# A change to a kernel

A Trainium2 kernel in raw Bass. Each change is traced through the code before it is run; then its result is given, and at the end why.

## The inputs

From the reference program:

~~~python
D_MODEL = 1024
BATCH = 1
SEQ = 256
DEPTH = 2
CTX_LEN = 256
GRID_W = 64
HEAD_DIM = 64
ATTN_WIDTH = D_MODEL // 2
SGU_WIDTH = D_MODEL // 4
FOURIER_WIDTH = D_MODEL // 4
MIX_WIDTH = ATTN_WIDTH + SGU_WIDTH + FOURIER_WIDTH
N_Q_HEADS = ATTN_WIDTH // HEAD_DIM
N_KV_HEADS = N_Q_HEADS // 4
KV_WIDTH = N_KV_HEADS * HEAD_DIM
SGU_HEAD_DIM = 64
N_SGU_HEADS = SGU_WIDTH // SGU_HEAD_DIM
FOURIER_GROUP_DIM = 64
N_FOURIER_GROUPS = FOURIER_WIDTH // FOURIER_GROUP_DIM
IN_WIDTH = ATTN_WIDTH + 2 * KV_WIDTH + 2 * SGU_WIDTH + FOURIER_WIDTH
Q_END = ATTN_WIDTH
K_END = Q_END + KV_WIDTH
V_END = K_END + KV_WIDTH
U_END = V_END + SGU_WIDTH
G_END = U_END + SGU_WIDTH
WINDOW = 128
BLOCK = 128
CHUNK = 128
D_FF = 4 * D_MODEL
ROPE_THETA = 10000.0
EPS = 1e-6
NEG_INF = -1e30
DEPTH_2 = 1
PLE_DIM = 256
LRU_WIDTH = D_MODEL
LRU_BLOCKS = 8
LRU_BLOCK = LRU_WIDTH // LRU_BLOCKS
CONV_WIDTH = 4
LRU_C = 8.0
LRU_A_MIN = 0.9
LRU_A_MAX = 0.999
GLA_HEADS = 4
GLA_RANK = 16
GLA_TAU = 16.0
def setup_inputs(seed=0):
    out = dict(first_inputs(seed))
    for name, value in second_inputs(seed + 1).items():
        if name != "x":
            out[name + "_2"] = value
    return out
def setup_inputs(seed=0):
    import zlib
    import numpy as np
    out = dict(_drawn_inputs(seed))
    spreads = {}
    factors = {'sink': 8.0,
     'b_sgu': 7.235,
     'g_sgu': 36.945,
     'ln2_g_2': 8.696,
     'ln2_b_2': 8.138,
     'w_ple_gate_2': 23.648,
     'b_ple_gate_2': 200.0,
     'p_2': 5.972,
     'w_ple_2': 5.931}
    for name, (base, spread) in spreads.items():
        noise = np.random.default_rng([zlib.crc32(name.encode()), seed]).standard_normal(out[name].shape)
        drawn = base * np.exp(spread * noise) if base else spread * noise
        out[name] = __import__('jax').numpy.asarray(drawn.astype(out[name].dtype))
    for name, factor in factors.items():
        out[name] = (out[name] * factor).astype(out[name].dtype)
    return out
~~~

## The kernel

This version passes the check below. Parts that the changes do not touch are left out, as marked.

~~~python
import math
from contextlib import ExitStack
import numpy as np
import concourse.bass as bass
from concourse import mybir
from concourse.alu_op_type import AluOpType as ALU
F32 = mybir.dt.float32
ACT = mybir.ActivationFunctionType
AX = mybir.AxisListType
NEXP = 32
CW = 4096
X, C = 0, 1
# ... lines 13 to 26 left out
        at, table = 0, {}
# ... lines 28 to 36 left out
        self.n, self.m, self.at, self.pool, self.turn, self.shut = [0] * 8, [0] * 8, {}, list(pool), 0, set()
# ... lines 38 to 44 left out
        self.at[key] = (b, self.n[b], self.m[b])
# ... lines 46 to 50 left out
        self.at[key] = (b, self.n[b], self.m[b])
# ... lines 52 to 54 left out
        self.at[key] = (b, self.n[b], self.m[b])
# ... lines 56 to 69 left out
        self.order, self.slot, self.nth, self.count, self.end, self.now, self.before = [], {}, {}, [0] * 8, {}, {}, {}
# ... lines 71 to 76 left out
class Steps:
    def __init__(self, sem):
        self.sem, self.n = sem, 0
    def up(self, ins):
        self.n += 1
        ins.then_inc(self.sem, 1)
def build(nc, A, out):
    (T1, W1), (T2, W2) = smalls()
    ctx = ExitStack()
    with ctx:
        def sb(name, w, p=128):
            return ctx.enter_context(nc.sbuf_tensor(name, [p, w], F32))
        def sem(name):
            return ctx.enter_context(nc.semaphore("s_" + name))
        SM1 = sb("SM1", max(W1, W2))
        XS_ = sb("XS", 4096)
        HN_ = sb("HN", 4096)
        CAT_ = sb("CAT", 4096)
        BIG = sb("BIG", 16384)
        RG = sb("RG", 3 * CW)
        STAT = sb("STAT", 512 * 3)
        MISC = sb("MISC", 1100)
        HOLD = sb("HOLD", 1024)
        MODT = sb("MODT", 96 * 2 + 16 * 6)
        BD = sb("BDN", 1024, 32)
        FLAG = ctx.enter_context(nc.sbuf_tensor("FLAG", [1, 40], mybir.dt.int32))
        PS = ctx.enter_context(nc.psum_tensor("PS", [128, 4096], F32))
        banks = [PS[:, 512 * i:512 * i + 512] for i in range(8)]
        def view(t, off, *dims):
            w = int(np.prod(dims))
            a = t[:, off:off + w]
            if len(dims) == 2:
                a = a.rearrange("p (a b) -> p a b", a=dims[0])
            elif len(dims) == 3:
                a = a.rearrange("p (a b c) -> p a b c", a=dims[0], b=dims[1])
            return a
        def s1(n, *dims):
            o, w = T1[n]
            return view(SM1, o, *(dims or (w,)))
        def s2(n, *dims):
            o, w = T2[n]
            return view(SM1, o, *(dims or (w,)))
        def ring(s):
            if s < 3:
                return RG[:, s * CW:(s + 1) * CW]
            if s < 7:
                return BIG[:, (s - 3) * CW:(s - 2) * CW]
# ... lines 124 to 126 left out
        s_full = [sem(f"full{i}") for i in range(8)]
        s_free = [sem(f"free{i}") for i in range(8)]
        s_landed = [sem(f"landed{i}") for i in range(8)]
        s_used = sem("used")
        s_cc, s_sm, s_in, s_sm2, s_sm3, s_out = (sem(n) for n in ("cc", "sm", "in", "sm2", "sm3", "out"))
        s_const, s_mod, s_coef, s_kz = (sem(n) for n in ("const", "mod", "coef", "kz"))
        s_sil, s_sq, s_psq, s_root = (sem(n) for n in ("sil", "sq", "psq", "root"))
        s_nrm, s_hn, s_x = (sem(n) for n in ("nrm", "hn", "x"))
        s_rq, s_rk, s_vss, s_vrt, s_vh, s_sg = (sem(n) for n in ("rq", "rk", "vss", "vrt", "vh", "sg"))
        s_mx, s_es, s_ex, s_pn = (sem(n) for n in ("mx", "es", "ex", "pn"))
        s_mt, s_ffh, s_sum = sem("mt"), sem("ffh"), sem("sum")
        s_ws, s_ws3, s_as, s_as3, s_pair, s_p1, s_hid, s_pq = (
            sem(n) for n in ("ws", "ws3", "as", "as3", "pair", "p1", "hid", "pq"))
        s_dve, s_act, s_pool = sem("dve"), sem("act"), sem("pool")
        XS = XS_[:, :].rearrange("p (k t) -> p k t", k=8)
        HN = HN_[:, :].rearrange("p (k t) -> p k t", k=8)
        CAT = CAT_[:, :].rearrange("p (k t) -> p k t", k=8)
        ones = MISC[:, 0:128]
# ... lines 145 to 147 left out
        SV = MISC[:, 662:1100]
        SILP = HOLD[:, 0:256].rearrange("p (k s) -> p k s", s=32)
        SILK = SM1[:, W1:W1 + 256]
        ROW = view(SM1, W1 + 256, 2, 512)
        FFH = view(BIG, 0, 32, 512)
        Q = [view(BIG, 1024 * s, 4, 256) for s in range(2)]
        KZ = view(BIG, 2048, 2, 512)
        V = view(BIG, 3072, 4, 128)
        U = [view(BIG, 3584 + 512 * s, 2, 256) for s in range(2)]
        GV = [view(BIG, 4608 + 512 * s, 2, 256) for s in range(2)]
        FT = [view(BIG, 5632 + 512 * s, 2, 256) for s in range(2)]
        GF = view(BIG, 6656, 2, 2, 256)
        P = view(BIG, 7680, 2, 2, 512)
        PT = view(BIG, 9728, 2, 2, 512)
        YM = [view(BIG, 14336 - 2560 * s, 8, 256) for s in range(2)]
        TMPB = [YM[s][:, 0:2, :].rearrange("p a b -> p (a b)") for s in range(2)]
        TMPA = view(BIG, 13824, 256)
        KR = view(BIG, 14080, 256)
# ... lines 166 to 198 left out
        WS1 = [view(CAT_, 3072 + 512 * i, 4, 128) for i in range(2)]
        WS2 = [view(SM1, o + 512 * i, 4, 128) for i in range(2)]
        WS4 = [view(STAT, 256 + 768 * i, 4, 128) for i in range(2)]
        AS1, AS2, AS4 = (view(CAT_, 1024 * i, 4, 256) for i in range(3))
        AS3 = HN[:, 0:4, 256:512]
        P1_, QS, QS7 = (HOLD[:, 256 * i:256 * i + 256] for i in range(3))
        def blocks(u):
            if u < UP:
                key, k, at, n = ("w_ff1", 0, 1 + u // 2), 4, 256 * (u % 2), 512
                k0 = 0
            else:
                key, k, at, n = ("w_ff2", 0, (u - UP) // 2), 8, 0, 256
                k0 = 4 * (u % 2)
            w = ring(R.slot[key]).rearrange("p (k n) -> p k n", n=n)
            return key, [w[:, k * half + k0:k * half + k0 + 4, at + 128 * row:at + 128 * row + 128]
# ... lines 214 to 217 left out
        def pair_sums(p):
            return [(view(HN_, 1024 * (p % 3), 4, 256) if p >= 16 else view(CAT_, 1024 * (1, 0, 2)[p % 3], 4, 256))[:, i, :]
# ... lines 220 to 232 left out
        def stat(s, slot):
            return STAT[:, 768 * s + 256 * slot:768 * s + 256 * slot + 256]
        XAP = view(BIG, 0, 8, 260)
        XA = view(BIG, 2080, 8, 256)
        R_ = view(BIG, 4128, 8, 256)
        S_ = view(BIG, 6176, 8, 256)
        I_ = view(BIG, 8224, 8, 256)
        Q2 = view(BIG, 10272, 4, 256)
        K2 = view(BIG, 11296, 4, 256)
        V2 = view(BIG, 12320, 2, 1024)
        LG = view(BIG, 14368, 4, 256)
        GLR = view(BIG, 15392, 256)
# ... lines 245 to 248 left out
        SIDE = XS[:, :, 256:512]
        YA, GA = S_, SIDE
        G4, A4 = view(HN_, 0, 4, 256), view(HN_, 1024, 4, 256)
# ... lines 252 to 256 left out
        PW = own(HN, 1)
        ID2 = MODT[:, 0:128]
        AL = 2.0 ** 0.25
        s_xz, s_xa, s_lab, s_lco, s_lth, s_la, s_lmu, s_lrt, s_ya = (
            sem(n) for n in ("xz", "xa", "lab", "lco", "lth", "la", "lmu", "lrt", "ya"))
        s_gl, s_lg, s_pga, s_pma, s_pmb = (sem(n) for n in ("gl", "lg", "pga", "pma", "pmb"))
        s_dec, s_et, s_qk, s_st, s_yb, s_ym = (sem(n) for n in ("dec", "et", "qk", "st", "yb", "ym"))
        s_zc, s_zn, s_h1 = (sem(n) for n in ("zc", "zn", "h1"))
        s_rmx, s_rex, s_gts, s_msk, s_flag = (sem(n) for n in ("rmx", "rex", "gts", "msk", "flag"))
        GATES = (("ga", 2), ("ma", 10), ("go", 8), ("mb", 12))
        BIASES = 24
        LGT = SV[:, 0:64].rearrange("p (a e) -> p a e", a=2)
        POS = SV[:, 0:64].rearrange("p (a e) -> p a e", a=2)
        MSK = SV[:, 128:192].rearrange("p (a e) -> p a e", a=2)
        TM = SV[:, 192:256].rearrange("p (a e) -> p a e", a=2)
        GTE = SV[:, 256:320].rearrange("p (a e) -> p a e", a=2)
        EQ = SV[:, 320:384].rearrange("p (a e) -> p a e", a=2)
        M8 = SV[:, 384:400].rearrange("p (a e) -> p a e", a=2)
        c4b = SV[:, 400:408].rearrange("p (a e) -> p a e", a=2)
        GTT = STAT[0:32, 1024:1280]
        IOTA, IOTA2, TRI, ONE1 = HOLD[:, 256:384], HOLD[:, 384:512], HOLD[:, 768:896], onet[:, 0:128]
# ... lines 278 to 284 left out
        AV = CAT_[:, 0:1024]
        AVT = CAT_[:, 1024:2048]
        YV = CAT_[:, 2048:3072]
        XT = CAT_[:, 2560:3072]
        SEL = CAT_[:, 3072:3328].rearrange("p (a s) -> p a s", a=2)
        SELG = CAT_[:, 3328:3584].rearrange("p (a s) -> p a s", a=2)
        SCT = STAT[:, 1280:1536]
        G1_, S1_ = (view(STAT, 512 * i, 2, 256) for i in range(2))
# ... lines 293 to 298 stand in the diff
            sem(n) for n in ("sel", "selg", "gh", "sgm", "av", "scat", "more", "mcopy"))
        s_dfull = [sem(f"dfull{i}") for i in range(8)]
        s_dfree = [sem(f"dfree{i}") for i in range(8)]
        s_dsg, s_dact = (sem(n) for n in ("dsg", "dact"))
# ... lines 303 to 310 stand in the diff
        @block.tensor
        def _(pe):
            def take(key, quiet=False):
                b = F.take(key, quiet)
                if F.n[b] > 1:
                    pe.wait_ge(s_free[b], F.n[b] - 1)
                return b
            def read_out(key):
# ... lines 319 to 349 left out
            def mean(key, ks, src, w):
                b = take(("ms",) + key)
# ... lines 352 to 355 left out
            def mean_summed(key, ks, src, w):
                b = take(("ms",) + key)
# ... lines 358 to 363 left out
            def mean_post(kind, l, s):
                key = ("p" + kind[0], l, s)
                total, last = (6, 0) if (kind, l) == ("ff", 0) else (0, 7)
                b = take(("ms",) + key)
                pe.wait_ge(s_sum, SUM[key] + 1)
                pe.matmul(banks[b][:, 0:256], ones, own(HN, s)[:, total, :], start=True, stop=False)
                pe.wait_ge(s_psq, psq(kind, l, s, 7))
                pe.matmul(banks[b][:, 0:256], ones, own(HN, s)[:, last, :], start=False, stop=True).then_inc(s_full[b], 1)
            def w_in(l, s, i):
                N = own(HN, s)
# ... lines 374 to 472 left out
            def merge(part, l, s):
                mean_summed((part, l, s), PARTS[part], own(HN, s), o512 if part == "mA" else o256)
# ... lines 475 to 483 left out
            def ff1(l, s, c, n):
                w = chunk(("w_ff1", l, c), ("h", l, X, 4 * c + 3)).rearrange("p (k n) -> p k n", k=8)
                b = take(("h", l, s, 4 * c + n))
                for k in range(8):
                    if c + n == 0:
                        pe.wait_ge(s_hn, NORM["ff", l, s] + k + 1)
                    m = pe.matmul(banks[b][:, 0:256], w[:, k, 128 * n:128 * n + 128], own(HN, s)[:, k, :], start=k == 0, stop=k == 7)
# ... lines 491 to 517 left out
            def down_unit(u):
# ... lines 519 to 527 left out
                for i in range(4):
                    p = 4 * (u - UP) + i
                    first, last = p % 16 == 0, p % 16 == 15
                    k1, k2, made = pair_tiles(p)
# ... lines 532 to 875 left out
            def upright(b):
                for i in range(4):
                    m = pe.transpose(banks[b][:, 128 * i:128 * i + 128], XT[:, 128 * i:128 * i + 128], ID2)
# ... lines 879 to 887 left out
            def activated(ex, half, wd):
                b = take(("at", ex, half))
                pe.wait_ge(s_av, 4 * ex + 2 * half + 2)
                for i in range(wd // 128):
                    c, hh = (2 * half + i // 2, i % 2) if wd == 512 else (2 * half + i, 0)
                    m = pe.transpose(banks[b][:, i * 128:i * 128 + 128], AV[:, c * 256 + hh * 128:c * 256 + hh * 128 + 128], ID2)
# ... lines 894 to 899 left out
            def expert(ex, broad):
# ... lines 901 to 921 left out
                for c in range(4):
                    if c % 2 == 0:
                        for q in c, c + 1:
                            b = take(("up", ex, q), quiet=True)
                            rows = slice(32 * q, 32 * q + 32)
                            onehot = ID2[rows, 32 * q + ex:32 * q + ex + 1].broadcast_to([32, cap])
# ... lines 928 to 943 left out
                for tt in range(2):
                    m = pe.transpose(banks[b][:, tt * 128:tt * 128 + 128], SELG[:, tt, :], ID2)
# ... lines 946 to 977 left out
            def dense(ex):
                b = dense_take(("gb", ex))
                selw = ID2[0:32, ex:ex + 1].broadcast_to([32, 128])
                pe.matmul(banks[b][:, 0:256], selw, GTT, start=True, stop=True).then_inc(s_dfull[b], 1)
                for c in range(4):
                    w = expert_chunk(ex, c)
                    for j in range(2):
                        b = dense_take(("g", ex, 2 * c + j))
                        for k in range(8):
                            m = pe.matmul(banks[b][:, 0:256], w[:, k, j * 256:j * 256 + 128], HN[:, k, 0:256], start=k == 0, stop=k == 7)
                        m.then_inc(s_dfull[b], 1)
                        b = dense_take(("u", ex, 2 * c + j), quiet=j == 1)
                        for k in range(8):
                            m = pe.matmul(banks[b][:, 0:256], w[:, k, j * 256 + 128:j * 256 + 256], HN[:, k, 0:256], start=k == 0, stop=k == 7)
# ... lines 992 to 1017 left out
            with nc.body("pe_sparse", valid_engines=[mybir.EngineType.PE]):
# ... lines 1019 to 1029 left out
                pe.sem_inc(s_join, 1)
# ... lines 1031 to 1033 left out
            def end_take(key):
                b = FZ.take(key)
                if FZ.n[b] > 1:
                    pe.wait_ge(s_zfree[b], FZ.n[b] - 1)
                return b
            FZ.turn = 4
            b = end_take(("mu",))
            for k in range(8):
# ... lines 1042 to 1063 stand in the diff
                with nc.body(f"pe_broad{ex}", parent=at, valid_engines=[mybir.EngineType.PE]):
                    expert(ex, True)
                    pe.br(f"pe_next{ex}").branch_hint(hints[ex, "out"])
            with nc.body("pe_dense", parent=fork, valid_engines=[mybir.EngineType.PE]):
                for b in range(4, 8):
                    pe.wait_ge(s_free[b], taken[b])
                for d in range(8):
                    pe.matmul(accap(d), BD[0:32, d * 128:d * 128 + 128], GTT, start=d % 2 == 0, stop=False, skip_group_check=True)
# ... lines 1072 to 1074 left out
                pe.sem_inc(s_join, 1)
                pe.br("pe_end")
        @block.scalar
        def _(act):
# ... lines 1079 to 1086 left out
            def evac(dst, key, fn=ACT.Copy, part=slice(0, 256), rows=slice(0, 128), bias=None, scale=None):
                b = full(key)
                if bias is not None:
                    i = act.activation(dst, banks[b][rows, part], fn, bias=bias)
                elif scale is not None:
                    i = act.activation(dst, banks[b][rows, part], fn, scale=scale)
# ... lines 1093 to 1100 left out
            def squares(l, s, kind):
                for k in range(8):
# ... lines 1103 to 1106 left out
                    act.activation(own(HN, s)[:, k, :], own(XS, s)[:, k, :], ACT.Square).then_inc(s_sq, 1)
            def merge_squares(part, l, s):
                for i, k in enumerate(PARTS[part]):
# ... lines 1110 to 1115 left out
                    act.activation(own(HN, s)[:, k, :], own(CAT, s)[:, k, :], ACT.Square).then_inc(s_sq, 1)
            def root(key, s=0, slot=0):
                freed(("ms",) + key)
                S.up(act.activation(stat(s, slot), HOLD[:, 256 * s:256 * s + 256], ACT.Ln))
                act.wait_ge(s_act, S.n)
                act.activation(stat(s, slot), stat(s, slot), ACT.Exp, scale=-0.5).then_inc(s_root, 1)
            def log_exp():
                act.preload_act_table_set("natural_log_exp_and_others")
            def shifted(kind, l, s):
# ... lines 1125 to 1127 left out
                for k in range(8):
                    act.wait_ge(s_nrm, NORM[kind, l, s] + k + 1)
                    n = own(HN, s)[:, k, :]
                    act.activation(n, n, ACT.Identity, bias=mod(l)[:, 8 * part + k, s:s + 1]).then_inc(s_hn, 1)
            def projected(l, s, i):
# ... lines 1133 to 1138 left out
                elif i == 4:
                    b = full(key)
                    act.activation(KZ[0:64, 0, ks], banks[b][0:64, 0:256], ACT.Copy)
                    act.activation(KZ[64:128, 1, ks], banks[b][64:128, 0:256], ACT.Copy).then_inc(s_free[b], 1)
# ... lines 1143 to 1150 left out
            def value_roots(l, s):
                act.wait_ge(s_vss, MIX[l, s] + 1)
                S.up(act.activation(SV[:, 32:40], SV[:, 16:24], ACT.Ln))
                act.wait_ge(s_act, S.n)
                act.activation(SV[:, 48:56], SV[:, 32:40], ACT.Exp, scale=-0.5).then_inc(s_vrt, 1)
# ... lines 1156 to 1161 left out
            def exponentials(l, s, i):
                wd = 512 if s == X else 256
                if i < 8:
# ... lines 1165 to 1169 left out
                    for hf in range(2):
                        b = full(("s", l, s, i, hf))
                        act.activation(P[:, par, hf, 0:wd], banks[b][:, 0:wd], ACT.Exp, bias=mx[:, hf:hf + 1], scale=0.125,
# ... lines 1173 to 1183 left out
            def joined(l, s, n):
                evac(YM[s][:, n, :], ("y", l, s, n))
                freed(("y", l, s, n))
                act.activation(own(HN, s)[:, n, :], YM[s][:, n, :], ACT.Square).then_inc(s_psq, 1)
# ... lines 1188 to 1192 left out
            def mlp_out(l, s, d):
                evac(own(CAT, s)[:, d, :], ("o2", l, s, d))
                freed(("o2", l, s, d))
                if l:
                    act.activation(own(HN, s)[:, d, :], own(CAT, s)[:, d, :], ACT.Square).then_inc(s_psq, 1)
# ... lines 1198 to 1207 left out
            def down_squares(s, d):
# ... lines 1209 to 1211 left out
                act.activation(own(HN, s)[:, at, :], own(CAT, s)[:, d, :], ACT.Square).then_inc(s_psq, 1)
            def down_sums(q):
# ... lines 1214 to 1216 left out
                act.activation(P1_, banks[b][:, 0:256], ACT.Copy).then_inc(s_p1, 1)
# ... lines 1218 to 1227 left out
            act.activation(SILK, HOLD[:, 0:256], ACT.Copy).then_inc(s_sil, 1)
# ... lines 1229 to 1371 left out
            act.dma_start(ID2, A["ident"]).then_inc(s_sm2, 16)
            def lru_gates(k):
                evac(R_[:, k, :], ("lr", k), ACT.Sigmoid, bias=s2("lru_b_r")[:, k:k + 1])
                evac(I_[:, k, :], ("li", k), ACT.Sigmoid, bias=s2("lru_b_i")[:, k:k + 1])
            for k in range(8):
                evac(XAP[:, k, 3:259], ("xa", k))
            c0, c1, c2, c3, c4 = (SV[:, 64 + 8 * i:72 + 8 * i] for i in range(5))
            act.wait_ge(s_sm2, 48)
            S.up(act.activation(c0, s2("lam"), ACT.Abs))
            act.wait_ge(s_act, S.n)
            act.activation(c0, c0, ACT.Exp, scale=-1.0).then_inc(s_lab, 1)
            evac(GLR[0:16, :], ("glr",), rows=slice(0, 16))
            def decays(h):
# ... lines 1385 to 1388 left out
                act.activation(ET, ET, ACT.Exp, scale=-1.0).then_inc(s_et, 1)
            for n in range(4):
                evac(Q2[:, n, :], ("q2", n), scale=128.0 ** -0.5)
                if n == 1:
# ... lines 1393 to 1396 left out
                    S.up(act.activation(A4, A4, ACT.Exp, scale=-1.0))
                    act.wait_ge(s_act, S.n)
                    act.activation(A4, A4, ACT.Ln, bias=1.0).then_inc(s_gl, 1)
# ... lines 1400 to 1406 left out
            for k in range(8):
                b, n, m = F.at[("lr", k)]
                act.wait_ge(s_free[b], n)
                act.activation(S_[:, k, :], R_[:, k, :], ACT.Tanh, scale=c4[:, k:k + 1]).then_inc(s_lth, 1)
            for k in range(8):
                act.activation(R_[:, k, :], R_[:, k, :], ACT.Exp, scale=c3[:, k:k + 1]).then_inc(s_la, 1)
# ... lines 1413 to 1418 left out
            for g, (name, c0_) in enumerate(GATES):
                for k in range(8):
                    if name == "ga":
                        evac(SIDE[:, k, :], (name, k), ACT.Gelu_apprx_tanh)
                    elif name == "ma":
                        act.wait_ge(s_ya, k + 1)
                        evac(XAP[:, k, 0:256], (name, k), ACT.Sigmoid)
                    elif name == "go":
                        act.wait_ge(s_pga, k + 1)
                        evac(SIDE[:, k, :], (name, k), ACT.Silu)
                    else:
                        act.wait_ge(s_pma, k + 1)
                        evac(XAP[:, k, 0:256], (name, k), ACT.Sigmoid)
# ... lines 1432 to 1443 left out
            for k in range(4):
                evac(PW[:, k, :], ("pw", k))
            for k in range(8):
                act.wait_ge(s_zc, k + 1)
                act.activation(SIDE[:, k, :], XS[:, k, 0:256], ACT.Square).then_inc(s_sq, 1)
            log_exp()
            root(("ln1",))
            for k in range(4, 8):
                evac(PW[:, k, :], ("pw", k))
            for k in range(8):
                act.wait_ge(s_zn, k + 1)
                act.activation(HN[:, k, 0:256], XS[:, k, 0:256], ACT.Identity, bias=s2("ln1_b")[:, k:k + 1]).then_inc(s_h1, 1)
            act.wait_ge(s_rmx, 1)
            for tt in range(2):
                act.activation(TM[:, tt, :], LGT[:, tt, :], ACT.Exp, bias=c4b[:, tt, 2:3]).then_inc(s_rex, 1)
# ... lines 1459 to 1465 left out
            def gathered(ex):
                evac(XT, ("xt", ex), part=slice(0, 512))
                b = full(("xg", ex))
                act.activation(XG[ex % 2][:, :, 0:64].rearrange("p (h i) s -> p h i s", h=2),
                               banks[b][:, :].rearrange("p (i h s) -> p h i s", i=4, h=2), ACT.Copy).then_inc(s_free[b], 1)
            def expert(ex, broad):
# ... lines 1472 to 1479 left out
                for c in range(4):
                    gh, sg = (v[:, c % 2, 0:128 * sides].rearrange("p (h n) -> p h n", h=sides) for v in (G1_, S1_))
                    act.wait_ge(s_gh, 4 * ex + c + 1)
                    act.activation(sg, gh, ACT.Sigmoid, scale=1.702).then_inc(s_sgm, 1)
                if ex + 1 < NEXP:
                    gathered(ex + 1)
                for c in range(2):
                    b, n, m = F.at["dn", ex, c]
                    act.wait_ge(s_used, 6 * ex + 5 + c)
                    act.activation(YV[:, c * wd:c * wd + wd], banks[b][:, 0:wd], ACT.Copy).then_inc(s_free[b], 1)
            def dense(ex):
# ... lines 1491 to 1494 left out
                act.activation(GBC[:, ex % 2, :], banks[b][:, 0:256], ACT.Copy).then_inc(s_dfree[b], 1)
                for f in range(8):
                    b, n, m = FG.at["g", ex, f]
                    act.wait_ge(s_dfree[b], n)
                    act.activation(SG[:, f % 2, :], GH[:, f % 2, :], ACT.Sigmoid, scale=1.702).then_inc(s_dsg, 1)
# ... lines 1500 to 1506 left out
            with nc.body("act_sparse", valid_engines=[mybir.EngineType.Activation]):
# ... lines 1508 to 1512 left out
                        jump.branch_hint(hints[ex])
                    with nc.body(f"act_narrow{ex}", valid_engines=[mybir.EngineType.Activation]):
                        expert(ex, False)
                        act.br(f"act_next{ex}")
                    nc.switch_bb(f"act_next{ex}")
                act.wait_ge(s_scat, NEXP)
                act.sem_inc(s_join, 1)
# ... lines 1520 to 1538 stand in the diff
                    act.br(f"act_next{ex}").branch_hint(hints[ex, "out"])
            with nc.body("act_dense", parent=fork, valid_engines=[mybir.EngineType.Activation]):
                for ex in range(NEXP):
                    dense(ex)
                act.wait_ge(s_dsg, 8 * NEXP)
                act.sem_inc(s_join, 1)
                act.br("act_end")
        @block.vector
        def _(dve):
# ... lines 1548 to 1555 left out
            def step(ins):
                D.up(ins)
                dve.wait_ge(D.sem, D.n)
            def turned(l, c):
# ... lines 1560 to 1562 left out
                bias = s1(f"b_ada{l}")[:, 4 * c:4 * c + 4].rearrange("p (j o) -> p j o", o=1).broadcast_to([128, 4, 2])
# ... lines 1564 to 1567 left out
                dve.tensor_tensor(mod(l)[:, 4 * c:4 * c + 4, :], sums, bias, ALU.add).then_inc(s_mod, 1)
# ... lines 1569 to 1572 left out
            def mean_read(key, eps, s=0):
                b = full(("ms",) + key)
                dve.tensor_scalar(HOLD[:, 256 * s:256 * s + 256], banks[b][:, 0:256], eps, None, ALU.add).then_inc(s_free[b], 1)
            def refined(key, s=0, slot=0):
                r, me, tm = stat(s, slot), HOLD[:, 256 * s:256 * s + 256], HOLD[:, 512 + 256 * s:768 + 256 * s]
                dve.wait_ge(s_root, ROOT[key] + 1)
                step(dve.tensor_tensor(tm, r, r, ALU.mult))
                step(dve.scalar_tensor_tensor(tm, tm, -0.5, me, ALU.mult, ALU.mult))
                step(dve.scalar_tensor_tensor(r, tm, 1.5, r, ALU.add, ALU.mult))
# ... lines 1582 to 1585 left out
            def prenorm(kind, l, s):
# ... lines 1587 to 1589 left out
                for k in range(8):
                    dve.scalar_tensor_tensor(own(HN, s)[:, k, :], own(XS, s)[:, k, :], coef(l, i)[:, k, s:s + 1], r,
                                             ALU.mult, ALU.mult).then_inc(s_nrm, 1)
            def post(kind, l, s):
# ... lines 1594 to 1598 left out
                for k in range(9):
                    if k < 8:
                        D.up(dve.scalar_tensor_tensor(Y[:, k, :], Y[:, k, :], coef(l, i)[:, k, s:s + 1], r, ALU.mult, ALU.mult))
                    if k:
                        dve.wait_ge(s_dve, first + k)
                        x = own(XS, s)[:, k - 1, :]
# ... lines 1605 to 1619 left out
            def value_norm(l, s):
# ... lines 1621 to 1625 left out
                step(dve.tensor_reduce(SV[:, 0:8], sq, AX.X, ALU.add))
                dve.tensor_scalar(SV[:, 16:24], SV[:, 0:8], 1.0 / 64, 1e-6, ALU.mult, ALU.add).then_inc(s_vss, 1)
                dve.wait_ge(s_vrt, MIX[l, s] + 1)
                r, tm = SV[:, 48:56], SV[:, 56:64]
                step(dve.tensor_tensor(tm, r, r, ALU.mult))
                step(dve.scalar_tensor_tensor(tm, tm, -0.5, SV[:, 16:24], ALU.mult, ALU.mult))
                step(dve.scalar_tensor_tensor(r, tm, 1.5, r, ALU.add, ALU.mult))
                rb = SV[:, 48:56].rearrange("p (a o) -> p a o", o=1).broadcast_to([128, 8, 64])
# ... lines 1634 to 1636 left out
            def gated(l, s):
                for j in range(2):
                    b = full(("sg", l, s, j))
                    cj = own(CAT, s)[:, 4 + j, :]
                    bias = s1(f"b_sgu{l}", 2, 128)[:, j:j + 1, :].broadcast_to([128, 2, 128])
                    dve.tensor_tensor(cj.rearrange("p (a t) -> p a t", t=128), banks[b][:, 0:256].rearrange("p (a t) -> p a t", t=128),
                                      bias, ALU.add).then_inc(s_free[b], 1)
# ... lines 1644 to 1682 left out
            def weight_sums(u):
# ... lines 1684 to 1692 left out
                dve.tensor_tensor(WS2[i], WS1[i], wa1, ALU.subtract).then_inc(s_ws, 1)
                dve.wait_ge(s_ws, 3 * u + 2)
                dve.tensor_tensor(WS4[i], wa2, WS2[i], ALU.subtract).then_inc(s_ws, 1)
            def half_sums():
                x1, x2, c1, c2 = (own(HN, s)[:, 4 * half:4 * half + 4, :] for s in (X, C) for half in range(2))
                dve.wait_ge(s_hn, NORM["ff", 0, X] + 8)
                dve.tensor_tensor(AS1, c1, x1, ALU.subtract).then_inc(s_as, 1)
                dve.wait_ge(s_as, 1)
                dve.tensor_tensor(AS2, c2, AS1, ALU.subtract).then_inc(s_as, 1)
                dve.wait_ge(s_as, 2)
                dve.tensor_tensor(AS4, x2, AS2, ALU.subtract).then_inc(s_as, 1)
                full(("h", 0, C, 3))
                dve.tensor_tensor(AS3, c2, c1, ALU.subtract).then_inc(s_as, 1)
            def pair_sum(p):
                k1, k2, made = pair_tiles(p)
# ... lines 1708 to 1719 left out
                dve.tensor_tensor(a4, x[:, k2, :], a2, ALU.subtract).then_inc(s_as, 1)
# ... lines 1721 to 1764 left out
            dve.memset(HOLD[:, 0:256], 0.0).then_inc(s_const, 1)
            dve.memset(ones, 1.0 / 1024).then_inc(s_const, 1)
# ... lines 1767 to 1916 left out
            for h in range(4):
                b = full(("lz", h))
                dve.tensor_scalar(G4[:, h, :], banks[b][:, 0:256], s2("gla_b")[:, h:h + 1], None, ALU.add).then_inc(s_free[b], 1)
# ... lines 1920 to 1999 left out
            for g, (name, c0_) in enumerate(GATES):
                for k in range(8):
                    freed((name, k))
                    if name == "ga":
                        dve.tensor_tensor(YA[:, k, :], YA[:, k, :], SIDE[:, k, :], ALU.mult).then_inc(s_pga, 1)
# ... lines 2005 to 2007 left out
                    elif name == "mb":
                        dve.tensor_tensor(SIDE[:, k, :], SIDE[:, k, :], XAP[:, k, 0:256], ALU.mult).then_inc(s_pmb, 1)
# ... lines 2010 to 2017 left out
                    if k == 7:
                        r = rstd(("gla", g), 1e-5)
                        for vt in range(2):
                            dve.scalar_tensor_tensor(YB[:, 2 * g + vt, :], OC[:, vt, :], s2("gla_g")[:, vt:vt + 1], r,
# ... lines 2022 to 2024 left out
            for k in range(8):
                b = full(("z", k))
                dve.scalar_tensor_tensor(XS[:, k, 0:256], XS[:, k, 0:256], AL, banks[b][:, 0:256], ALU.mult, ALU.add).then_inc(s_free[b], 1)
            b = full(("mu",))
            dve.tensor_copy(HOLD[:, 0:256], banks[b][:, 0:256]).then_inc(s_free[b], 1)
            freed(("mu",))
            for k in range(8):
                dve.tensor_tensor(XS[:, k, 0:256], XS[:, k, 0:256], HOLD[:, 0:256], ALU.subtract).then_inc(s_zc, 1)
            r = rstd(("ln1",), 1e-5)
            for k in range(8):
                dve.scalar_tensor_tensor(XS[:, k, 0:256], XS[:, k, 0:256], s2("ln1_g")[:, k:k + 1], r, ALU.mult, ALU.mult).then_inc(s_zn, 1)
            brt = s2("b_router").rearrange("p (o e) -> p o e", o=1).broadcast_to([128, 2, 32])
# ... lines 2037 to 2119 left out
            def dense(ex):
                bup = s2("b_up", 32, 16)
# ... lines 2122 to 2146 left out
            step(dve.tensor_copy(SV[:, 0:64], banks[b][:, 0:64]))
            dve.wait_ge(s_sm3, 48)
            select(0)
            step(dve.tensor_reduce(SV[0:1, 410:411], banks[b][0:1, 64:96], AX.X, ALU.max))
            dve.tensor_scalar(FLAG[0:1, 32:33], SV[0:1, 410:411], 128.0, None, ALU.is_gt).then_inc(s_flag, 1)
# ... lines 2152 to 2159 left out
            with nc.body("dve_sparse", valid_engines=[mybir.EngineType.DVE]):
# ... lines 2161 to 2169 left out
                    nc.switch_bb(f"dve_next{ex}")
                dve.wait_ge(s_scat, NEXP)
                dve.sem_inc(s_join, 1)
                dve.br("dve_end")
            nc.switch_bb("dve_end")
            dve.wait_ge(s_join, 3)
            D = Steps(s_dvez)
            for k in range(8):
# ... lines 2178 to 2187 stand in the diff
            dve.tensor_scalar(HOLD[:, 0:256], banks[b][:, 0:256], 1e-5, None, ALU.add).then_inc(s_zfree[b], 1)
            dve.wait_ge(s_zrt, 1)
# ... lines 2190 to 2204 stand in the diff
                with nc.body(f"dve_broad{ex}", parent=at, valid_engines=[mybir.EngineType.DVE]):
                    expert(ex, True)
                    dve.br(f"dve_next{ex}").branch_hint(hints[ex, "out"])
            D = Steps(s_dveg)
            with nc.body("dve_dense", parent=fork, valid_engines=[mybir.EngineType.DVE]):
                for ex in range(NEXP):
                    dense(ex)
                dve.wait_ge(s_dact, 8 * NEXP)
                dve.sem_inc(s_join, 1)
                dve.br("dve_end")
        @block.gpsimd
        def _(pool):
            S = Steps(s_pool)
            def add(H, i, k, last, key):
# ... lines 2219 to 2221 left out
                if last:
                    pool.wait_ge(s_pool, S.n)
                    pool.sem_inc(s_sum, 1)
            def sums(key, ks):
                H, ks, n = own(HN, key[2]), ks if len(ks) == 2 else ks[:-1], 0
# ... lines 2227 to 2231 left out
            def post(kind, l, s, n):
                pool.wait_ge(s_psq, psq(kind, l, s, n))
                add(own(HN, s), 0, n, n == 6, None)
# ... lines 2235 to 2249 left out
            def weight_sum(u):
                key, (wa1, wa2, wb1, wb2) = blocks(u)
                pool.wait_ge(s_ws, 3 * u + 1)
                pool.tensor_tensor(wb1, wa1, wb1, ALU.subtract).then_inc(s_ws3, 1)
            def pair_sum(p):
                k1, k2, made = pair_tiles(p)
# ... lines 2256 to 2264 left out
                pool.tensor_tensor(pair_sums(p)[2], c[:, k2, :], c[:, k1, :], ALU.subtract).then_inc(s_as3, 1)
            def down_post(d):
                for s in X, C:
                    pool.wait_ge(s_psq, psq("ff", 0, s, d))
                    add(own(HN, s), 6, 7, d == 6, None)
                    pool.wait_ge(s_pool, S.n)
                    pool.sem_inc(s_pq, 1)
# ... lines 2272 to 2296 left out
        def _(sp):
            def landing(key, src):
                sp.dma_start(ring(R.slot[key]), src).then_inc(s_landed[R.slot[key]], 16)
            def full(key):
                b, n, m = F.at[key]
                sp.wait_ge(s_full[b], m)
# ... lines 2303 to 2311 left out
            sp.dma_start(SM1[:, 0:first], A["sm1"][:, 0:first]).then_inc(s_cc, 16)
            early = [k for k in R.order if k in R.end]
            for i, key in enumerate(early):
# ... lines 2315 to 2317 left out
                if key == ("w_in", 0, C, 1):
                    sp.dma_start(SM1[:, first:W1], A["sm1"][:, first:W1]).then_inc(s_sm, 16)
            sp.wait_ge(s_ym, 8)
            sp.dma_start(HOLD[:, 256:512], A["iota"]).then_inc(s_sm3, 16)
            sp.dma_start(HOLD[:, 768:896], A["tri"]).then_inc(s_sm3, 16)
            for i in range(6 * NEXP + 2):
                key = ("expert", i // 6, i % 6) if i < 6 * NEXP else ("w_ple_gate", i - 6 * NEXP)
                if 4 <= i < 7:
                    full(R.end[R.now[R.turn[i]]])
                if i == 7:
                    full(("z", 7))
                    sp.dma_start(BUPR, A["b_up_rows"]).then_inc(s_sm3, 16)
                    full(("pw", 7))
# ... lines 2331 to 2340 stand in the diff
    pos = np.arange(256)
    row, col = (pos // 64).astype(np.float32), (pos % 64).astype(np.float32)
    inv = (np.float32(10000.0) ** (-np.arange(16, dtype=np.float32) / np.float32(16))).astype(np.float32)
    ar, ac = row[:, None] * inv[None], col[:, None] * inv[None]
    ang = np.concatenate([ar, ar, ac, ac], 1).astype(np.float64)
    c["ropec"] = np.tile(np.cos(ang).T, (2, 1))
    c["ropes"] = np.tile(np.sin(ang).T, (2, 1))
    rot = np.zeros((128, 128))
# ... lines 2349 to 2372 left out
def pack(table, width, vals):
    sm = np.zeros((128, width), np.float32)
    for n, (o, w) in table.items():
        v = np.asarray(vals[n])
        v = v.reshape(v.shape[0], -1)
        assert v.shape[1] == w, (n, v.shape, w)
# ... lines 2379 to 2385 left out
def layout(inp):
# ... lines 2387 to 2422 left out
    for n, s in (("conv_b", "conv_b_2"), ("lru_b_r", "lru_b_r_2"), ("lru_b_i", "lru_b_i_2"), ("lam", "lru_lambda_2"),
                 ("gla_b", "gla_b_gate_2"), ("gla_g", "gla_norm_g_2"), ("ln1_g", "ln1_g_2"), ("ln1_b", "ln1_b_2"),
                 ("ln2_g", "ln2_g_2"), ("ln2_b", "ln2_b_2"), ("b_ple", "b_ple_gate_2")):
# ... lines 2426 to 2459 left out
~~~

## The check

Each version is built for the chip and then run in the instruction-level simulator with its race detector on. The run must end, and the outputs must be finite and agree with the reference within bounds. A version can fail by a data race, a semaphore race, a deadlock, NaN or inf, wrong values, a read of memory that it has not written, or a refusal by the build. The simulator fills memory that was never written with NaN and refuses most reads of bytes that still belong to an earlier tile.

## Change 1, to the kernel above

~~~diff
--- before.py
+++ after.py
@@ -293,6 +293,8 @@
         U1_ = view(HOLD, 0, 2, 512)[:, :, 0:256]
         BUPR = CAT_[:, 3584:4096]
         ZO = CAT_[:, 0:2048].rearrange("p (k t) -> p k t", k=8)
+        ZG = view(BIG, 8192, 8, 257)
+        EB = SV[:, 414:422]
         def accap(d):
             return banks[d // 2][:, (d % 2) * 256:(d % 2) * 256 + 256]
         s_sel, s_selg, s_gh, s_sgm, s_av, s_scat, s_more, s_mcopy = (
@@ -303,8 +305,8 @@
         s_join = sem("join")
         s_zfull = [sem(f"zfull{i}") for i in range(8)]
         s_zfree = [sem(f"zfree{i}") for i in range(8)]
-        s_zz, s_zzc, s_zsq, s_zrt, s_zn2, s_h2, s_fin = (
-            sem(n) for n in ("zz", "zzc", "zsq", "zrt", "zn2", "h2", "fin"))
+        s_zz, s_zzc, s_zg, s_zsq, s_zsum, s_zrt, s_zr, s_zn2, s_h2, s_eb, s_ev, s_es2, s_fin = (
+            sem(n) for n in ("zz", "zzc", "zg", "zsq", "zsum", "zrt", "zr", "zn2", "h2", "eb", "ev", "es2", "fin"))
         s_dvef, s_dveg, s_dvez, s_actf, s_actg, s_actz = (sem(n) for n in ("dvef", "dveg", "dvez", "actf", "actg", "actz"))
         FG, FZ = Fills(range(4, 8)), Fills(range(8))
         block = ctx.enter_context(nc.Block())
@@ -1042,22 +1044,22 @@
                 pe.wait_ge(s_zz, k + 1)
                 m = pe.matmul(banks[b][:, 0:256], ones, XS[:, k, 0:256], start=k == 0, stop=k == 7)
             m.then_inc(s_zfull[b], 1)
-            b = end_take(("ms",))
-            for k in range(8):
-                pe.wait_ge(s_zsq, k + 1)
-                m = pe.matmul(banks[b][:, 0:256], ones, SIDE[:, k, :], start=k == 0, stop=k == 7)
-            m.then_inc(s_zfull[b], 1)
             for c in range(2):
                 s, nth = R.get(("w_ple_gate", c), R.turn[(6 * NEXP + c) % 8])
+                assert s in (3, 4)
                 pe.wait_ge(s_landed[s], 16 * nth)
                 w = ring(s).rearrange("p (k n) -> p k n", k=8)
                 for n in range(4):
                     b = end_take(("e", 4 * c + n))
                     for k in range(8):
                         if c + n == 0:
-                            pe.wait_ge(s_h2, k + 1)
-                        m = pe.matmul(banks[b][:, 0:256], w[:, k, 128 * n:128 * n + 128], HN[:, k, 0:256], start=k == 0, stop=k == 7)
+                            pe.wait_ge(s_zg, k + 2)
+                        m = pe.matmul(banks[b][:, 0:257], w[:, k, 128 * n:128 * n + 128], ZG[:, k, :], start=k == 0, stop=k == 7)
                     m.then_inc(s_zfull[b], 1)
+                    if c == 0 and n == 1:
+                        b = end_take(("ms",))
+                        pe.wait_ge(s_zsum, 1)
+                        pe.matmul(banks[b][:, 0:256], ones, SIDE[:, 0, :], start=True, stop=True).then_inc(s_zfull[b], 1)
             for ex in range(NEXP):
                 was, at = ahead[ex]
                 F.back(was)
@@ -1520,19 +1522,26 @@
                 act.br("act_end")
             nc.switch_bb("act_end")
             act.wait_ge(s_join, 3)
+            act.wait_ge(s_zz, 8)
+            act.activation(ZG[:, :, 256:257], s2("ln2_b", 8, 1), ACT.Copy).then_inc(s_zg, 1)
+            act.wait_ge(s_zg, 1)
             for k in range(8):
                 act.wait_ge(s_zzc, k + 1)
+                act.activation(ZG[:, k, 0:256], XS[:, k, 0:256], ACT.Copy, scale=s2("ln2_g")[:, k:k + 1]).then_inc(s_zg, 1)
+            for k in range(8):
                 act.activation(SIDE[:, k, :], XS[:, k, 0:256], ACT.Square).then_inc(s_zsq, 1)
             b, n, m = FZ.at["ms",]
             act.wait_ge(s_zfree[b], n)
             act.activation(stat(0, 0), HOLD[:, 0:256], ACT.Sqrt).then_inc(s_zrt, 1)
             for k in range(8):
+                b, n, m = FZ.at["e", k]
                 act.wait_ge(s_zn2, k + 1)
                 act.activation(HN[:, k, 0:256], XS[:, k, 0:256], ACT.Identity, bias=s2("ln2_b")[:, k:k + 1]).then_inc(s_h2, 1)
-            for k in range(8):
-                b, n, m = FZ.at["e", k]
                 act.wait_ge(s_zfull[b], m)
-                act.activation(ZO[:, k, :], banks[b][:, 0:256], ACT.Sigmoid, bias=s2("b_ple")[:, k:k + 1]).then_inc(s_zfree[b], 1)
+                act.activation(EB[:, k:k + 1], banks[b][:, 256:257], ACT.Identity, bias=s2("b_ple")[:, k:k + 1]).then_inc(s_eb, 1)
+                act.wait_ge(s_eb, k + 1)
+                act.wait_ge(s_ev, k + 1)
+                act.activation(ZO[:, k, :], ZO[:, k, :], ACT.Sigmoid, bias=EB[:, k:k + 1]).then_inc(s_es2, 1)
             for ex in range(NEXP):
                 with nc.body(f"act_broad{ex}", parent=ahead[ex], valid_engines=[mybir.EngineType.Activation]):
                     expert(ex, True)
@@ -2178,10 +2187,14 @@
                 dve.scalar_tensor_tensor(XS[:, k, 0:256], HN[:, k, 0:256], AL, accap(k), ALU.mult, ALU.add).then_inc(s_zz, 1)
             b, n, m = FZ.at["mu",]
             dve.wait_ge(s_zfull[b], m)
-            dve.tensor_copy(HOLD[:, 0:256], banks[b][:, 0:256]).then_inc(s_zfree[b], 1)
-            dve.wait_ge(s_zfree[b], n)
             for k in range(8):
-                dve.tensor_tensor(XS[:, k, 0:256], XS[:, k, 0:256], HOLD[:, 0:256], ALU.subtract).then_inc(s_zzc, 1)
+                i = dve.tensor_tensor(XS[:, k, 0:256], XS[:, k, 0:256], banks[b][:, 0:256], ALU.subtract).then_inc(s_zzc, 1)
+            dve.wait_ge(s_zzc, 8)
+            dve.sem_inc(s_zfree[b], 1)
+            for k in range(1, 8):
+                dve.wait_ge(s_zsq, k + 1)
+                step(dve.tensor_tensor(SIDE[:, 0, :], SIDE[:, 0, :], SIDE[:, k, :], ALU.add))
+            dve.sem_inc(s_zsum, 1)
             b, n, m = FZ.at["ms",]
             r, tm = stat(0, 0), HOLD[:, 512:768]
             dve.wait_ge(s_zfull[b], m)
@@ -2190,15 +2203,23 @@
             step(dve.reciprocal(r, r))
             step(dve.tensor_tensor(tm, r, r, ALU.mult))
             step(dve.scalar_tensor_tensor(tm, tm, -0.5, HOLD[:, 0:256], ALU.mult, ALU.mult))
-            step(dve.scalar_tensor_tensor(r, tm, 1.5, r, ALU.add, ALU.mult))
-            for k in range(8):
-                dve.scalar_tensor_tensor(XS[:, k, 0:256], XS[:, k, 0:256], s2("ln2_g")[:, k:k + 1], r, ALU.mult, ALU.mult).then_inc(s_zn2, 1)
-            for k in range(8):
+            dve.scalar_tensor_tensor(r, tm, 1.5, r, ALU.add, ALU.mult).then_inc(s_zr, 1)
+            dve.wait_ge(s_zr, 1)
+            dve.wait_ge(s_zg, 9)
+            def gate(k):
                 b, n, m = FZ.at["e", k]
-                dve.wait_ge(s_zfree[b], n)
-                dve.wait_ge(s_h2, k + 1)
-                step(dve.tensor_tensor(ZO[:, k, :], ZO[:, k, :], PW[:, k, :], ALU.mult))
-                dve.tensor_tensor(ZO[:, k, :], ZO[:, k, :], HN[:, k, 0:256], ALU.add).then_inc(s_fin, 1)
+                dve.tensor_tensor(XS[:, k, 0:256], ZG[:, k, 0:256], r, ALU.mult).then_inc(s_zn2, 1)
+                dve.wait_ge(s_zfull[b], m)
+                dve.tensor_tensor(ZO[:, k, :], banks[b][:, 0:256], r, ALU.mult).then_inc(s_ev, 1)
+            for k in range(9):
+                if k < 8:
+                    gate(k)
+                if k:
+                    b, n, m = FZ.at["e", k - 1]
+                    dve.wait_ge(s_es2, k)
+                    dve.sem_inc(s_zfree[b], 1)
+                    step(dve.tensor_tensor(ZO[:, k - 1, :], ZO[:, k - 1, :], PW[:, k - 1, :], ALU.mult))
+                    dve.tensor_tensor(ZO[:, k - 1, :], ZO[:, k - 1, :], HN[:, k - 1, 0:256], ALU.add).then_inc(s_fin, 1)
             D = Steps(s_dvef)
             for ex in range(NEXP):
                 D.n, at = ahead[ex]
@@ -2331,10 +2352,10 @@
                 if i >= 8:
                     sp.wait_ge(s_used, i - 7)
                 landing(key, source(key))
-            for c in range(2):
-                sp.wait_ge(s_fin, 4 * c + 4)
-                sp.dma_start(out[:, 4 * c:4 * c + 4, :], ZO[:, 4 * c:4 * c + 4, :]).then_inc(s_out, 16)
-            sp.wait_ge(s_out, 32)
+            for k0, k1 in (0, 4), (4, 7), (7, 8):
+                sp.wait_ge(s_fin, k1)
+                sp.dma_start(out[:, k0:k1, :], ZO[:, k0:k1, :]).then_inc(s_out, 16)
+            sp.wait_ge(s_out, 48)
 def constants():
     c = {}
     c["ident"] = np.eye(128)
~~~

### Trace

1. The diff, hunk by hunk.
- New views: `ZG` is BIG columns 8192 to 10247 as [8, 257]; `EB` is `SV[:, 414:422]`.
- Six new semaphores: `s_zg`, `s_zsum`, `s_zr`, `s_eb`, `s_ev`, `s_es2`.
- PE: the gate matmuls read `ZG` and write 257 columns; `("ms",)` becomes one matmul on `SIDE[:, 0, :]`, taken after `("e", 1)`.
- ACT: fills `ZG`, squares afterwards, reads column 256 of each e bank into `EB`, runs the Sigmoid in place on `ZO`.
- DVE: subtracts the mean straight from PSUM, sums `SIDE`, reads e banks in `gate(k)`, frees them after `s_es2`.
- SP: three output DMAs instead of two.

2. Does `ZG` overlap live data in BIG? `ring(s)` for 3 ≤ s < 7 is `BIG[:, (s-3)*CW:(s-2)*CW]`. Slot 3 is 0..4095, slot 4 is 4096..8191, slot 5 is 8192..12287. `ZG` spans 8 × 257 = 2056 columns, so it lies in slot 5. The gate weights are i = 192 and 193, turns 0 and 1; `assert s in (3, 4)` covers them. `R.turn` is left out, so the assert cannot be evaluated. Slot 5 last held an expert chunk, landed by DMA and read by PE; ACT writes `ZG` only after `act.wait_ge(s_join, 3)`, which includes PE's increment. What PE waits on before `pe.sem_inc(s_join, 1)` is left out. `EB` at 414..421 sits inside SV's 438 columns and clear of `c4b` (400..407) and `SV[0:1, 410:411]`.

3. Who writes `ZG` before PE reads it? The bias column copy raises `s_zg` to 1, and chunk k raises it to k + 2. PE waits `s_zg >= k + 2` on the first group: 2 for k = 0, 6 for k = 4, 9 for k = 7. Each chunk waits `s_zzc >= k + 1` for the centred `XS`. All increments come from ACT, whose queue is strict FIFO. The first write follows `act.wait_ge(s_zz, 8)`, which also covers the last `accap` read. Every column PE reads has a writer.

4. Operand legality. 257 fp32 columns are 1028 bytes, inside one 2 KiB bank. `s2("ln2_b", 8, 1)` is [128, 8, 1] and matches `ZG[:, :, 256:257]`. Each new DVE `tensor_tensor` has at most one PSUM input, and all operands start at partition 0. The printed passing code uses a pointer scale with Tanh and Exp; `evac` with Copy shows only an immediate scale. The Trainium skill's "ScalarE activation tables" page says Copy gets its own operand handling in the back end, without detailing it, while also stating that pointer scales work for any table. A refusal stays a small open risk.

5. Algebra. With zc the centred value, W^T(g·zc·r + b) = r·W^T(g·zc) + W^T b, since r is per token and equal on all partitions. Columns 0..255 times `r` give the first term; column 256 plus `b_ple` gives `EB`. The Sigmoid argument matches the old one. `XS = ZG * r` plus `ln2_b` reproduces `HN`. `ones` holds 1/1024, so one matmul over the summed squares gives the variance.

6. Bank assignment. `Fills.take` is left out; `FZ.turn = 4` over `range(8)` suggests round robin: mu 4, e0 5, e1 6, ms 7, e2 0, e3 1, e4 2, e5 3, e6 4, e7 5. Banks 0..3 hold `accap`, whose reads finish at `s_zz` = 8, seen by PE in the mu loop. e6 waits `s_zfree[4] >= 1`, raised after `dve.wait_ge(s_zzc, 8)`. e7 waits `s_zfree[5] >= 1`, raised by DVE after `s_es2 >= 1`. That needs only e0, ms and `r`, none of which is behind e7, so no cycle forms. ACT's `wait_ge(s_zfree[7], 1)` is met by the printed `tensor_scalar` into `HOLD`.

7. `SIDE` and `XS` hazards. Squares lost their own `s_zzc` wait, but the preceding loop already waited up to 8. DVE's first add waits `s_zsq >= 2`, covering chunks 0 and 1; the last waits 8, and `step` precedes `dve.sem_inc(s_zsum, 1)`. `gate(k)` overwrites `XS[:, k]` after both `s_zsq` 8 and `s_zg` 9. `HOLD[:, 0:256]` now has one writer here, the variance `tensor_scalar`. `dve.wait_ge(s_zr, 1)` guards `r`. The removed `dve.wait_ge(s_h2, k + 1)` is the next question.

8. Is `HN[:, k-1]` complete before DVE adds it? DVE waits `s_es2 >= k`. On ACT the Identity into `HN` comes first, then the `EB` activation, then `act.wait_ge(s_eb, k + 1)`, then the Sigmoid. DVE therefore sees completion of a later instruction on a strict FIFO queue, with no direct wait on `s_h2`. This is less direct than before and is a possible report at the first add, late in trip 1.

9. Do ACT and DVE meet in an e bank? ACT in trip k: `act.wait_ge(s_zn2, k + 1)`, the `HN` Identity, `act.wait_ge(s_zfull[b], m)`, then it reads `banks[b][:, 256:257]`. DVE in `gate(k)`: the `XS` multiply raises `s_zn2` to k + 1, `dve.wait_ge(s_zfull[b], m)`, then it reads `banks[b][:, 0:256]` and raises `s_ev`.
- k = 0, bank 5: both reads are released by `s_zfull[5]` and by DVE's first multiply. ACT waits `s_ev >= 1` only after its PSUM read; DVE never waits on `s_eb`. The two reads have no order.
- k = 4, bank 2: ACT has seen `s_zn2` 5 and `s_ev` 4, the latter covering `gate(3)` only. DVE's read of bank 2 raises `s_ev` to 5, which ACT awaits after its own read. DVE has seen `s_es2` 3, well short of ACT's trip 4.
- k = 7, bank 5 again: the same gap, with `s_ev` 7 seen and 8 required.
The Trainium skill's "PSUM — Partial Sum Buffer" page states that any two of the engines on one bank and quadrant collide, a ScalarE read with a VectorE read included, and also at disjoint columns. Both reads cover all 128 partitions. This is an unordered pair in one bank on every trip, independent of which bank `take` returns. Formerly only ACT read the e banks.

10. Remaining places. `ZO[:, k]` passes DVE to ACT by `s_ev` and back by `s_es2`. The free of bank b follows `s_es2`, hence both readers. SP waits `s_fin` 4, 7 and 8 for rows 0..3, 4..6 and 7; three DMAs give 48, as `sp.wait_ge(s_out, 48)` expects, and only the full total is awaited.

11. Weighing. The build risks (the assert, Copy with a pointer scale) rest on unseen behaviour and are not counted as faults. Values and counts agree. The missing order between ACT's read of column 256 and DVE's read of columns 0..255 exists on every schedule and arises at k = 0, before the weaker `HN` question. Whether the detector reports two reads of one bank is the main uncertainty. The forecast is a PSUM bank conflict on `("e", 0)`.

Verdict before the run: it fails with a data race (chance of passing: 27 in 100).

### Result

The version failed with a data race.

~~~text
PsumBankConflict: PSUM bank conflict (core 0): Activation READ(PS) and the earlier DVE READ(PS) both use PSUM bank 5, partitions 0-31, and nothing orders them: the earlier instruction is DVE instruction #2031 and engine Activation is only synchronized with DVE instructions through #2030.
Prior Instruction I-28752 : DVE TensorTensor wait:S[s_zfull5]>=1 out=[dt.float32@CAT_set:[[4096, 128], [1, 256]]] in=[dt.float32@PS_set+2560:[[4096, 128], [1, 256]], dt.float32@STAT_set:[[1536, 128], [1, 256]]] op=AluOpType.mult  update:S[s_ev]++1
Current Instruction I-23181 : ACT Activation wait:S[s_zfull5]>=1 out=[dt.float32@MISC_set+1076:[[1100, 128], [1, 1]]] in=[dt.float32@PS_set+2816:[[4096, 128], [1, 1]], dt.float32@SM1_set+1126:[[7182, 128], [1, 1]], 1, 0] func=ActivationFunctionType.Identity  update:S[s_eb]++1
~~~

## Trying a fix

Step 9 found this at k = 0: DVE #2031 is `gate(0)`'s bank-5 multiply, raising `s_ev`; ACT reads column 2816 = 2560 + 256, synchronized only through #2030, likely the `s_zn2` multiply. Moving the existing `s_ev` wait before the `EB` read orders all eight pairs.

~~~diff
--- before.py
+++ after.py
@@ -1539,7 +1539,7 @@
                 act.activation(HN[:, k, 0:256], XS[:, k, 0:256], ACT.Identity, bias=s2("ln2_b")[:, k:k + 1]).then_inc(s_h2, 1)
                 act.wait_ge(s_zfull[b], m)
+                act.wait_ge(s_ev, k + 1)
                 act.activation(EB[:, k:k + 1], banks[b][:, 256:257], ACT.Identity, bias=s2("b_ple")[:, k:k + 1]).then_inc(s_eb, 1)
                 act.wait_ge(s_eb, k + 1)
-                act.wait_ge(s_ev, k + 1)
                 act.activation(ZO[:, k, :], ZO[:, k, :], ACT.Sigmoid, bias=EB[:, k:k + 1]).then_inc(s_es2, 1)
             for ex in range(NEXP):
~~~

`s_ev` at k + 1 marks DVE's read of that bank as complete before ACT reads it. `gate(k)` waits on nothing from ACT's trip k, so no cycle forms, and no count changes. PE reuses the bank only after `s_es2`, which follows both reads. The `HN` add ordered through the later Sigmoid, and the values, remain untested; in-order completion on ACT should cover the first. Chance of passing: 88 in 100.

The patched version passed the check.

The pass confirms that the moved `s_ev` wait orders DVE's read of each e bank before ACT's read of column 256, and it leaves no cycle or wrong value for the check to report; the patched version was not run on a chip. It cures the fault. It gives up only the freedom of ACT's `EB` read to come before or beside DVE's read. No other printed place needs mending for this slip.

## Why change 1 failed

The rule in the Trainium skill's "PSUM — Partial Sum Buffer" page decides it: two engines may not use one bank and quadrant unordered, even for two reads at disjoint columns. Before the change ACT was the only reader of the e banks, so no such pair existed there.

A run on a chip would go wrong whenever the two reads overlap in time: the page reports `PSUM_COLLISION`, status 1004 and mostly wrong read data (not run).

The trace in hindsight. The forecast was right, and step 9 decided it. One clause of step 6 is false: the free of bank 5 does not need only e0, ms and `r`, because DVE raises it in trip 1 after `gate(1)`, which also waits for e1. PE issues e1 before e7, so the conclusion that no cycle forms stands.

The result settles three doubts. The detector reports two reads of one bank. The build accepted `assert s in (3, 4)` and the Copy with a pointer scale.

Step 6 guessed round robin from the left-out `Fills.take`; the message confirms bank 5 for `("e", 0)` only. Step 2 rested on the left-out `R.turn` and PE's waits before `s_join`.

The order that step 8 doubted is the same in the patched version: DVE reads `HN` after `s_es2`, with no wait on `s_h2`. The checker did not report it; it was not run on a chip.

To carry over. When a change lets a second engine read or write a PSUM bank in the same quadrant, check that waits order one engine's access to be complete before the other's begins; a wait placed after the second access does not. Disjoint columns and read-only access do not exempt the pair; different quadrants do.
